# A change to a kernel

A Trainium2 kernel in raw Bass. Each change is traced through the code before it is run; then its result is given, and at the end why.

## The inputs

From the reference program:

~~~python
D_MODEL = 2048
BATCH = 1
SEQ = 256
DEPTH = 1
GLA_HEADS = 4
GLA_DK = (D_MODEL // 2) // GLA_HEADS
GLA_DV = D_MODEL // GLA_HEADS
GLA_GATE_RANK = 16
GLA_GATE_NORMALIZER = 16.0
GLA_CHUNK = 64
MLA_HEADS = 16
MLA_Q_RANK = D_MODEL // 4
MLA_KV_RANK = 512
MLA_NOPE = 128
MLA_ROPE = 64
MLA_V = 128
ROPE_THETA = 10000.0
Q_BLOCK = 128
FFN_HIDDEN = ((8 * D_MODEL // 3 + 255) // 256) * 256
NORM_EPS = 1e-6
N_MOD = 6
IN_WIDTHS = (GLA_HEADS * GLA_DK, GLA_HEADS * GLA_DK, GLA_HEADS * GLA_DV, GLA_HEADS * GLA_DV,
             GLA_GATE_RANK, MLA_Q_RANK, MLA_KV_RANK, MLA_ROPE, D_MODEL, D_MODEL)
IN_TOTAL = sum(IN_WIDTHS)
DEPTH_2 = 2
HEAD_DIM = 128
RET_HEADS = 6
RET_W = RET_HEADS * HEAD_DIM
RET_CHUNK = 128
DIFF_HEADS = 4
DIFF_QK = HEAD_DIM // 2
DIFF_W = DIFF_HEADS * HEAD_DIM
LRU_W = 768
LRU_BLOCKS = 8
LRU_BW = LRU_W // LRU_BLOCKS
CONV_W = 4
LRU_C = 8.0
D_MIX = RET_W + DIFF_W + LRU_W
D_IN = sum(SPLIT_SIZES)
EPS = 1e-6
_drawn_inputs = setup_inputs
def setup_inputs(seed=0):
    out = dict(first_inputs(seed))
    for name, value in second_inputs(seed + 1).items():
        if name != "x":
            out[name + "_2"] = value
    return out
def setup_inputs(seed=0):
    import zlib
    import numpy as np
    out = dict(_drawn_inputs(seed))
    spreads = {}
    factors = {'norm_mix_g': 5.543,
     'gla_onorm_g': 8.0,
     'mla_q_norm_g': 8.0,
     'mla_kv_norm_g': 8.0,
     'norm_ffn_g': 4.69,
     'lru_ba_2': 49.81,
     'lru_bx_2': 25.188}
    for name, (base, spread) in spreads.items():
        noise = np.random.default_rng([zlib.crc32(name.encode()), seed]).standard_normal(out[name].shape)
        drawn = base * np.exp(spread * noise) if base else spread * noise
        out[name] = __import__('jax').numpy.asarray(drawn.astype(out[name].dtype))
    for name, factor in factors.items():
        out[name] = (out[name] * factor).astype(out[name].dtype)
    return out
~~~

## The kernel

This version passes the check below. Parts that the changes do not touch are left out, as marked.

~~~python
import math
from contextlib import ExitStack
import numpy as np
import concourse.bass as bass
from concourse import mybir
F32 = mybir.dt.float32
F32R = mybir.dt.float32r
I32 = mybir.dt.int32
ACT = mybir.ActivationFunctionType
ALU = mybir.AluOpType
AX_X = mybir.AxisListType.X
P = 128
S = 256
# ... lines 14 to 63 left out
        tok = (t * P + i)[:, None]
# ... lines 65 to 83 left out
class Queue:
    def __init__(self, sem):
        self.sem, self.items, self.count, self.met = sem, [], 0, {}
    def unmet(self, after):
        need = {}
        stack = list(after)
        while stack:
            t = stack.pop()
            if t is None:
# ... lines 93 to 95 left out
            elif t[1] > self.met.get(t[0].name, 0):
                need[t[0].name] = (t[0], max(t[1], need.get(t[0].name, t)[1]))
        for name, t in need.items():
            self.met[name] = t[1]
        return list(need.values())
# ... lines 101 to 129 left out
    def get(self):
        i = self.n % len(self.aps)
        assert not self.held[i]
        self.n += 1
        self.held[i] = True
        return i, self.aps[i], self.free[i]
# ... lines 136 to 138 left out
def kernel_body(nc, I, CST, LVL, MSK, out, dbg=None):
    with ExitStack() as ctx:
        program(nc, ctx, I, CST, LVL, MSK, out, dbg)
def program(nc, ctx, I, CST, LVL, MSK, out, dbg):
# ... lines 143 to 163 left out
    RAW = take("raw", [NRAW, 2, 512])
# ... lines 165 to 189 left out
    if dbg is not None:
# ... lines 191 to 210 left out
    def a_fn(o, i, fn, *after, scale=1.0, bias=None, accum=None):
        kw = {"scale": scale}
        if bias is not None:
            kw["bias"] = bias
        if accum is not None:
            kw["accum_out"] = accum
        return act(lambda e: e.activation(o, i, fn, **kw), *after)
    def a_copy(o, i, *after, scale=None):
        if scale is None:
# ... lines 220 to 223 left out
    def ts(o, i, s1, s2, op0, op1, *after):
        if s2 is None:
# ... lines 226 to 229 left out
    def split(hi, lo, src, scale, *after):
        a = a_copy(hi, src, *after, scale=scale)
        if scale is None:
            d = tt(lo, src, hi.bitcast(F32), ALU.subtract, a, *after)
        else:
            d = stt(lo, src, scale, hi.bitcast(F32), ALU.mult, ALU.subtract, a, *after)
        return [a, d]
    def split_bank(parts, *after):
        a = [a_copy(hi, src, *after, scale=scale) for hi, lo, src, scale in parts]
        return a + [stt(lo, src, scale, hi.bitcast(F32), ALU.mult, ALU.subtract, a, *after) for hi, lo, src, scale in parts]
    def rsqrt(dst, ss, n, *after):
        d = ts(dst, ss, 1.0 / n, EPS, ALU.mult, ALU.add, *after)
        return pool(lambda e: e.tensor_tensor(dst, dst, cst[:, C_HALF:C_HALF + 2][:, 0:dst.shape[1]], ALU.pow), d, first)
    def dump(name, ap, *toks):
        if dbg is not None and name in dbg:
# ... lines 245 to 264 left out
    def row_load(rows, r0, ap, n):
        src = ap.rearrange("(r p) -> r p", p=P)
        c_first.add(sp, lambda e: e.dma_start(rows[r0:r0 + n, :], src))
# ... lines 268 to 283 left out
    def do_dma(n):
# ... lines 285 to 287 left out
        for dst, src in c["src"]:
            o = raw_at(s, c["kn"])[:, :, dst]
            raw_sem[s].add(sp, lambda e, o=o, src=src: e.dma_start(o, src), raw_free[s])
# ... lines 291 to 305 left out
    def run_ahead(n):
        while st["prep"] < min(n + LOOK + 1, len(chunks)):
            while st["dma"] < len(chunks) and raw_last[raw_slot(st["dma"])] < st["prep"]:
# ... lines 309 to 322 left out
    def drain(*gens):
        for g in gens:
            while g in side:
# ... lines 326 to 328 left out
    def gemm(name, wsrc, K, N, stat_of, evac, pre=None, order=None, turned=False, kn=2):
        order = order or tuple(range(0, K, kn))
        job = {"turned": turned, "kn": kn,"name": name, "N": N, "K": K, "stat": stat_of, "evac": evac, "pre": pre, "kind": "gemm", "chunks": [], "order": order}
        for k in order:
            job["chunks"].append({"kind": "w", "kn": kn, "first": False, "N": N * kn // 2, "src": wsrc(k)})
# ... lines 334 to 338 left out
    def ada(b):
        w = I["ada_w"][0]
        job = {"kind": "ada", "b": b, "chunks": []}
        for k in range(0, KD, 2):
            job["chunks"].append({"kind": "ada", "kn": 2, "first": b < 8, "N": 512, "src": [(slice(0, 512), cols(w, k, b * 512, 512))]})
        return job
    tok = {}
# ... lines 346 to 351 left out
    def first_loads():
# ... lines 353 to 368 left out
        for n, name in enumerate(("positions", "positions_2")):
            src = I[name].rearrange("o (t p) -> p (o t)", p=P)
            c_first.add(sp, lambda e, n=n, src=src: e.dma_start(posi[:, 2 * n:2 * n + 2], src, allow_slow_non_contiguous=True))
        for n, name in enumerate(("q1", "k1", "q2", "k2")):
            src = I[f"diff_lambda_{name}_2"].partition_broadcast(P)
            c_first.add(sp, lambda e, n=n, src=src: e.dma_start(lamv[:, :, n, :], src))
# ... lines 375 to 403 left out
    def tables():
# ... lines 405 to 426 left out
        for l in range(2):
            junk = w1(f"junk{l}", 57 + l, [2, 64])
            ds = []
            for n in range(2):
                ds.append(dve(lambda e, n=n, l=l, junk=junk: e.tensor_tensor_reduce(
# ... lines 432 to 434 left out
            aa.append(a_fn(lamc[:, l, 2:4], lamc[:, l, 0:2], ACT.Exp, ds))
# ... lines 436 to 446 left out
        while "loga" not in tok:
# ... lines 448 to 458 left out
    GM = w1("gm", 16, [D])
    GF = w1("gf", 48, [D])
    def ada_block(job):
# ... lines 462 to 469 left out
        if v in (2, 5):
            t = mm(bk[:, :], ones, acc[:, s, 0, :], True, True, d, first, fr, inc=True)
            dst = GM if v == 2 else GF
            a = a_copy(dst[:, jb * 512:(jb + 1) * 512], bk[:, :], t, tok["mla_ok" if v == 2 else "ffn_ok"])
# ... lines 474 to 519 left out
    def ada_first_unit(job, ci):
# ... lines 521 to 529 left out
        src, col = raw_at(c["raw"]), cact[:, 0, :]
        if ci == 0:
            d = ts(acc[:, s, 0, :], src[:, 0, :], col[:, k:k + 1], None, ALU.mult, None, c["here"], t_c, acc_free[s])
        else:
            d = stt(acc[:, s, 0, :], src[:, 0, :], col[:, k:k + 1], acc[:, s, 0, :], ALU.mult, ALU.add, c["here"], job["acc"])
        job["acc"] = [d]
        if ci % 4 == 3:
            t = stt(acc[:, s, 0, :], src[:, 1, :], col[:, k + 1:k + 2], acc[:, s, 0, :], ALU.mult, ALU.add, c["here"], d)
            job["acc"] = [t]
        else:
            t = mm(gp[2 + s][0:1, :], col[:, k + 1:k + 2], src[:, 1, :], ci == 0, False, c["here"], t_c, row_bank_free[s], inc=True)
# ... lines 541 to 545 left out
    def ada_unit(job, ci):
# ... lines 547 to 555 left out
        for kk in range(2):
            k = 2 * ci + kk
            src, o = RAW[:, c["raw"], kk, :], acc[:, s, 0, :]
            if k == 0:
                d = ts(o, src, cact[:, 0, k:k + 1], None, ALU.mult, None, c["here"], t_c, acc_free[s])
            else:
                d = stt(o, src, cact[:, 0, k:k + 1], o, ALU.mult, ALU.add, c["here"], job["tok"])
# ... lines 563 to 566 left out
    def gemm_unit(job, ci):
# ... lines 568 to 580 left out
        if job["turned"]:
# ... lines 582 to 587 left out
            for kk in range(kn):
                k = job["order"][ci] + kk
                hh, hl, need = job["stat"](k)
                for n, o in enumerate(banks):
                    fs = slice(n * P, n * P + o.shape[0])
                    mm(o, wh[:, kk, fs], hh, k == 0, False, need, c["ready"], gp_free[g])
                    mm(o, wl[:, kk, fs], hh, False, False)
                    last = mm(o, wh[:, kk, fs], hl, False, k == K - 1, inc=(kk == kn - 1 and n == len(banks) - 1))
        else:
            banks = [gp[2 * g][:, 0:N], gp[2 * g + 1][:, 0:N]]
            for kk in range(2):
                k = 2 * ci + kk
                hh, hl, need = job["stat"](job["order"][ci] + kk)
                for t, o in enumerate(banks):
                    tk = slice(t * P, (t + 1) * P)
                    mm(o, hh[:, tk], WHI[:, w, kk, 0:N], k == 0, False, need, c["ready"], gp_free[g])
# ... lines 604 to 611 left out
    def first_norm(j):
        yield
        need = [xn, tok[f"mod0_{j}"], tok[f"mod1_{j}"]]
        yield from norm_T(X, modc[:, 1, :], modc[:, 0, :], need, hraw, hraw_free, [], range(4 * j, 4 * j + 4, 2))
# ... lines 616 to 619 left out
    def norm_T(src, a_col, b_col, need, hr, hr_free, free, ks):
        for k in ks:
            i, bk, fr = tp.get()
            for n in range(2):
                for t in range(2):
                    t_ = tr(bk[:, (2 * n + t) * P:(2 * n + t + 1) * P], src[:, t, (k + n) * P:(k + n + 1) * P], P,
                            need, fr, inc=(n == 1 and t == 1))
            tok["turned"] = t_
            if b_col is None:
                r = split_bank([(HH[:, k + n, :], HL[:, k + n, :], bk[:, n * S:(n + 1) * S], a_col[:, k + n:k + n + 1]) for n in range(2)],
                               t_, need, free)
                tp.put(i, r)
            else:
                s = (k // 2) % 2
                ds = [a_fn(hr[:, s, n, :], bk[:, n * S:(n + 1) * S], ACT.Identity, t_, need, hr_free[s], scale=a_col[:, k + n:k + n + 1],
                           bias=b_col[:, k + n:k + n + 1]) for n in range(2)]
                tp.put(i, ds)
                yield
                r = split(HH[:, k:k + 2, :], HL[:, k:k + 2, :], hr[:, s, :, :], None, ds, free)
# ... lines 639 to 641 left out
    def Hs(k):
        while h_tok[k] is None:
# ... lines 644 to 662 left out
    STG = [w1(f"stg{i}", 69 + 4 * i, [2, 512]) for i in range(2)]
# ... lines 664 to 670 left out
    def stage(ps, t, scale=None, fn=ACT.Copy):
# ... lines 672 to 674 left out
        r = [a_copy(STG[s][:, n, 0:N], ps[n], t, stg_free[s], scale=None if scale is None else scale[:, n:n + 1]) for n in range(2)]
        return s, r
    first_w = []
    def lvl_loads():
        need = tok["h_done"]
        c_lvl.add(pool, lambda e: e.dma_start(LV[:, :, :], LVL.rearrange("p (l t) -> p l t", l=NLVL)), need)
        c_lvl.add(pool, lambda e: e.dma_start(MK[:, :, :], MSK.rearrange("p (l t) -> p l t", l=NMASK)), need)
        c_gk.add(pool, lambda e: e.dma_start(GKW[64:80, :], I["gla_gk_w"][0]), need)
        c_gk.add(pool, lambda e: e.dma_start(GKW[80:81, :], I["gla_gk_b"]), need)
# ... lines 684 to 689 left out
    def gk_gen(pgt, krf):
        while "exps" not in tok:
# ... lines 692 to 716 left out
        while "rope" not in tok:
# ... lines 718 to 734 left out
    def ev_T(dst, f0, key):
        def ev(ps, t):
            r = [a_copy(dst[:, f0 + n, :], ps[n], t, tok["h_done"]) for n in range(2)]
# ... lines 738 to 746 left out
    def gkw_done():
        while "gkw_free" not in tok:
# ... lines 749 to 756 left out
    def levels():
        need = [tok["loga"], tok["qt"], tok["kt"], c_lvl.token()]
# ... lines 759 to 762 left out
        for lv in range(9):
            for half in range(2):
                fb0 = 4 * half
                if lv < 8:
                    e_tok = []
                    for p in range(2):
                        i, bk, fr = tp.get()
                        for n in range(2):
                            for t in range(2):
                                fb = fb0 + 2 * p + n
                                wl = lv if lv < 7 else (7 if t == 0 else 8)
                                t1 = mm(bk[:, (2 * n + t) * P:(2 * n + t + 1) * P], LOGA[:, t, fb * P:(fb + 1) * P], LV[:, wl, :],
                                        True, True, need, fr, inc=(n == 1 and t == 1))
# ... lines 776 to 780 left out
                    if lv < 7:
                        d1 = tt(QF[:, :, :], QT[:, fb0:fb0 + 4, :], FF[:, :, :], ALU.mult, e_tok, qk_free, need)
                        d2 = tt(KF[:, :, :], KT[:, fb0:fb0 + 4, :], FF[:, :, :], ALU.mult, e_tok, qk_free, need)
                    else:
                        d1 = tt(QF[:, :, P:S], QT[:, fb0:fb0 + 4, P:S], FF[:, :, P:S], ALU.mult, e_tok, qk_free, need)
                        d2 = tt(KF[:, :, 0:P], KT[:, fb0:fb0 + 4, 0:P], FF[:, :, 0:P], ALU.mult, e_tok, qk_free, need)
# ... lines 787 to 790 left out
                else:
                    qk = need
# ... lines 793 to 826 left out
    def gla_gen():
        while "loga" not in tok or len(tok.get("qt", [])) < 8 or len(tok.get("kt", [])) < 8:
            yield
        yield from levels()
        while len(tok.get("v", [])) < 8:
            yield
        done = []
        for h in range(4):
            for t in range(2):
# ... lines 836 to 845 left out
                while len(tok.get("sg", [])) < 2 * (h + 1):
# ... lines 847 to 867 left out
    def ev_lat(name, gain):
        def ev(ps, t):
# ... lines 870 to 877 left out
            def gen():
                yield
                while "gla_done" not in tok:
# ... lines 881 to 896 left out
    M = at("m", x_off, [4, 2, 512])
# ... lines 898 to 906 left out
    def ev_ygla(j):
        def ev(ps, t):
            s, r = tok["sga"]
            ds = [tt(M[:, j, n, :], ps[n], STG[s][:, n, :], ALU.mult, t, r, tok["v_free"]) for n in range(2)]
            stg_free[s] = ds
            tok.setdefault("m", []).extend(ds)
            if j == 3:
                tok["ogfree"] = [t]
            return ds
# ... lines 916 to 950 left out
        d = tt(sx[:, :], bk[:, 0:384], cst[:, C_MB:C_MB + 384], ALU.add, t1, sxf)
        mx, nm, sm, rc = scol(2), scol(2), scol(2), scol(2)
        cut = [slice(0, P), slice(P, 384)]
        m = [dve(lambda e, n=n: e.tensor_reduce(mx[:, n:n + 1], sx[:, cut[n]], AX_X, ALU.max), d) for n in range(2)]
        d1 = ts(nm, mx, -scale, None, ALU.mult, None, m)
        a = [a_fn(sx[:, cut[n]], sx[:, cut[n]], ACT.Exp, d, d1, bias=nm[:, n:n + 1], scale=scale, accum=sm[:, n:n + 1]) for n in range(2)]
        return d, a, sm, rc, cut
    def pair_gen(p, qtok, kvtok):
        s = p % 2
        kv, QS = KV[s], QSS[s]
        while p and f"scored{p - 1}" not in tok:
            yield
        c_ = COS[:, :, 0:32].unsqueeze(2).broadcast_to([P, 2, 2, 32])
        s_ = SIN[:, :, 0:32].unsqueeze(2).broadcast_to([P, 2, 2, 32])
        q1, q2 = QS[:, :, :, 128:160], QS[:, :, :, 160:192]
        d1 = tt(RR[:, :, :, 0:32], q1, c_, ALU.mult, qtok, tok["rope"], pair_free[0])
        d2 = tt(RR[:, :, :, 32:64], q2, c_, ALU.mult)
        d3 = tt(RB[:, :, :, 0:32], q2, s_, ALU.mult)
        d4 = tt(RB[:, :, :, 32:64], q1, s_, ALU.mult)
        d5 = tt(RR[:, :, :, 0:32], RR[:, :, :, 0:32], RB[:, :, :, 0:32], ALU.subtract, d1, d3)
        d6 = tt(RR[:, :, :, 32:64], RR[:, :, :, 32:64], RB[:, :, :, 32:64], ALU.add, d2, d4)
        i, bk, fr = tp.get()
        for h in range(2):
            for t in range(2):
                t1 = tr(bk[:, (2 * h + t) * P:(2 * h + t + 1) * P], QS[:, t, h, 0:P], P, qtok, fr, inc=(h == 1 and t == 1))
        aq = a_copy(QNT[:, :, :], bk[:, :].rearrange("p (a b) -> p a b", a=2), t1, pair_free[0])
        tp.put(i, aq)
        yield
        i, bk, fr = tp.get()
        for h in range(2):
            for t in range(2):
                t1 = tr(bk[:, (2 * h + t) * P:(2 * h + t + 1) * P], kv[:, t, h, 0:P], P, kvtok, fr, inc=(h == 1 and t == 1))
        ak = a_copy(KNT[:, :, :], bk[:, :].rearrange("p (a b) -> p a b", a=2), t1, pair_free[0])
        tp.put(i, ak)
        yield
        i, bk, fr = tp.get()
        for t in range(2):
            t1 = tr(bk[:, t * P:(t + 1) * P], RR[:, t, :, :].rearrange("p a b -> p (a b)"), P, d5, d6, fr, inc=(t == 1))
        ar = a_copy(QRT[:, :], bk[:, 0:S], t1, pair_free[0])
        tp.put(i, ar)
        qs_free[s] = [t1, d1, d2, d3, d4]
        yield
        yield
        while p and f"turned{p - 1}" not in tok:
            yield
        parts = []
        for h in range(2):
            i, bk, fr = tp.get()
            r0 = 64 * h
            for t in range(2):
                c0, n = (0, P) if t == 0 else (P, S)
                mm(bk[:, c0:c0 + n], QNT[:, h, t * P:(t + 1) * P], KNT[:, h, 0:n], True, False, aq, ak, ar, tok["krt"], fr)
                t1 = mm(bk[:, c0:c0 + n], QRT[r0:r0 + 64, t * P:(t + 1) * P], KRT[r0:r0 + 64, 0:n], False, True, inc=(t == 1))
            parts.append(softmax_rows(bk, t1, SX[h], sx_free[h] + tok["mla_ok"], MSCALE))
            tp.put(i, parts[h][0])
            yield
        pair_free[0] = [t1]
        tok[f"scored{p}"] = True
        sm = []
        for h, (d, a, total, rc, cut) in enumerate(parts):
            r = dve(lambda e, rc=rc, total=total: e.reciprocal(rc, total), a)
            sm.append([ts(SX[h][:, cut[n]], SX[h][:, cut[n]], rc[:, n:n + 1], None, ALU.mult, None, r) for n in range(2)])
            yield
        yield
        pt = []
        for h in range(2):
            i, bk, fr = tp.get()
            for n in range(3):
                t1 = tr(bk[:, (0, 1, 2)[n] * P:(n + 1) * P], SX[h][:, n * P:(n + 1) * P], P, sm[h], fr, inc=(n == 2))
            sx_free[h] = [t1]
            a = a_copy(PT[h][:, :], bk[:, 0:384], t1, pt_free[h], tok["mla_ok"])
            tp.put(i, a)
            pt.append(a)
# ... lines 1024 to 1029 stand in the diff
            mm(bk[:, c0:c0 + S], kv[:, 0, h, P:2 * P], PT[h][:, 0:S], True, False, pt[h], kvtok, fr)
            t1 = mm(bk[:, c0 + P:c0 + S], kv[:, 1, h, P:2 * P], PT[h][:, S:384], False, True, inc=True)
# ... lines 1032 to 1040 stand in the diff
        tp.put(i, r)
        tok.setdefault("ot", {})[p] = r
        yield
    def ot_stat(k):
        o = OTA if k < 8 else OTB
        while k // 2 not in tok.get("ot", {}):
            step()
        return o[0][:, k % 8, :], o[1][:, k % 8, :], tok["ot"][k // 2]
    def ev_gb(j):
        def ev(ps, t):
            r = [a_fn(SGB[:, j, n, :], ps[n], ACT.Sigmoid, t, tok["sg_free"]) for n in range(2)]
            tok.setdefault("sgb", []).append(r)
            if j == 3:
                tok["h_free"] = [t]
            return r
        return ev
    MT = [(w1("mtah", 24, [8, S], F32R), w1("mtal", 36, [8, S], F32R)), (w1("mtbh", 68, [8, S], F32R), w1("mtbl", 44, [8, S], F32R))]
    def ev_ymla(j):
        def ev(ps, t):
            if j == 0:
                tok["pairs_done"] = everything()
            ds = []
            for n in range(2):
                d = tt(SGB[:, j, n, :], SGB[:, j, n, :], ps[n], ALU.mult, t, tok["sgb"][j])
                ds.append(tt(M[:, j, n, :], M[:, j, n, :], SGB[:, j, n, :], ALU.add, d, tok["m"]))
            def gen():
                yield
                for h in range(2):
                    k = 4 * j + 2 * h
                    i, bk, fr = tp.get()
                    for n in range(2):
                        for q in range(2):
                            t1 = tr(bk[:, (2 * n + q) * P:(2 * n + q + 1) * P], M[:, j, q, (2 * h + n) * P:(2 * h + n + 1) * P], P, ds, fr,
                                    inc=(n == 1 and q == 1))
                    o = MT[k // 8]
                    r = split(o[0][:, k % 8:k % 8 + 2, :], o[1][:, k % 8:k % 8 + 2, :], bk[:, :].rearrange("p (a b) -> p a b", a=2), None,
                              t1, tok["pairs_done"])
                    tp.put(i, r)
                    tok.setdefault("mt", {})[k] = r
                    tok["m_read"] = [t1]
                    yield
            gens[f"mt{j}"] = launch(gen())
            return ds
        return ev
    def mt_stat(k):
        o = MT[k // 8]
        while k // 2 * 2 not in tok.get("mt", {}):
            step()
        return o[0][:, k % 8, :], o[1][:, k % 8, :], tok["mt"][k // 2 * 2]
    XR = [w1(f"xr{i}", 56 + 4 * i, [2, 512]) for i in range(2)]
    XJ = w1("xj", 76, [512])
    x_cols = I["x"].rearrange("o (t p) (j n) -> p (o t) j n", p=P, n=512)
    xr_free = [[], []]
    xss = [scol(8), scol(8)]
    xj_tok = [None]
    def ev_xo(j):
        def ev(ps, t):
            s = j % 2
            lt = c_xr[s].add(pool, lambda e: e.dma_start(XR[s][:, :, :], x_cols[:, :, j, :]), xr_free[s], tok["sgb_free"])
            ds = []
            for n in range(2):
                xs = X[:, n, j * 512:(j + 1) * 512]
                d = tt(xs, ps[n], GM[:, j * 512:(j + 1) * 512], ALU.mult, t, tok["gate2"], tok["m_read"])
                ds.append(d)
                d = tt(xs, xs, XR[s][:, n, :], ALU.add, d, lt)
                tok.setdefault("x2", []).append(d)
                xr_free[s] = [d]
                xj_tok[0] = a_fn(XJ[:, :], xs, ACT.Square, d, xj_tok[0], tok["pairs_done"], accum=xss[0][:, 4 * n + j:4 * n + j + 1])
            if j == 3:
                h_tok[:] = [None] * KD
                launch(ffn_norm())
            return ds
        return ev
    def row_norm(xss_, need):
        ss, rs = scol(2), scol(2)
        ds = [dve(lambda e, n=n: e.reduce_sum(ss[:, n:n + 1], xss_[:, 4 * n:4 * n + 4], AX_X), need) for n in range(2)]
        return rs, rsqrt(rs, ss, D, ds)
# ... lines 1118 to 1122 left out
    SL = [w1(f"sl{i}", 56 + 4 * i, [2, S]) for i in range(2)]
    hraw2 = w1("hraw2", 64, [2, 2, S])
    def ffn_norm():
# ... lines 1126 to 1129 left out
        need = []
        def scale(j):
            cj = slice(j * 512, (j + 1) * 512)
            need.append([ts(XN[:, t, cj], X[:, t, cj], rs[:, t:t + 1], None, ALU.mult, None, a, tok["x2"], free) for t in range(2)])
        scale(0)
        for j in range(4):
            for pair, _ in enumerate(norm_T(XN, modc[:, 3, :], modc[:, 2, :], [need[j], tok[f"mod3_{j}"], tok[f"mod4_{j}"]], hraw2, hr_free,
# ... lines 1137 to 1141 left out
        tok["xn_free"] = [tok["turned"]]
        tok["gfb"] = c_gb.add(pool, lambda e: e.dma_start(GFB[:, :], I["final_norm_g"].partition_broadcast(P)), tok["ffn_ok"])
    f_cnt = [0]
    def ev_fg(ps, t):
        s = f_cnt[0] % 2
        f_cnt[0] += 1
        r = [a_fn(SL[s][:, n, :], ps[n], ACT.Silu, t, sl_free[s], tok["ffn_ok"]) for n in range(2)]
        tok["sl"] = (s, r)
        return r
    sl_free = [[], []]
    a_tok = {}
    def ev_fu(k0):
        def ev(ps, t):
            s, r = tok["sl"]
            ds = [tt(SL[s][:, n, :], SL[s][:, n, :], ps[n], ALU.mult, t, r) for n in range(2)]
            a_tok[k0] = sl_free[s] = split(AH[:, k0:k0 + 2, :], AL[:, k0:k0 + 2, :], SL[s][:, :, :], None, ds, tok["a_free"], tok["xn_free"])
            return ds
        return ev
    def a_stat(k):
        while k // 2 * 2 not in a_tok:
            step()
        return AH[:, k, :], AL[:, k, :], a_tok[k // 2 * 2]
    def later_T(gen):
        yield
        yield from gen
    x3j = w1("x3j", 64, [512])
    def ev_dn(half, j):
        def ev(ps, t):
            ds = []
            for n in range(2):
                xs = X[:, n, j * 512:(j + 1) * 512]
                d = tt(YD[:, n, :], ps[n], GF[:, j * 512:(j + 1) * 512], ALU.mult, t, tok["gate5"], yd_free[0])
                ds.append(d)
                d = tt(xs, xs, YD[:, n, :], ALU.add, d, tok["xn_free"], tok["x2"])
                yd_next.append(d)
                tok.setdefault("x3", []).append(d)
                if half == 1:
                    xj_tok[0] = a_fn(x3j[:, :], xs, ACT.Square, d, xj_tok[0], tok["ffn_ok"], accum=xss[1][:, 4 * n + j:4 * n + j + 1])
            yd_free[0] = list(yd_next)
            del yd_next[:]
            if j == 3:
                tok["a_free"] = [t]
            if half == 1:
                if j == 0:
                    h_tok[:] = [None] * KD
                launch(later_T(norm_T(X, cact[:, 1, :], None, [tok["x3"][-2:], d_fp], None, None, tok["h_read"], range(4 * j, 4 * j + 4, 2))))
                if j == 3:
                    launch(layer_first())
            return ds
        return ev
    YD = w1("yd", 72, [2, 512])
    yd_free, yd_next = [[]], []
    for b in (4, 0, 5, 1, 6, 2, 7, 3):
        jobs.append(ada(b))
    gkr_src = lambda k: [(slice(0, 64), cols(w_in, k, o_kr, 64)), (slice(64, 80), cols(w_in, k, o_gk, 16))]
    gemm("gk", gkr_src, KD, 80, Hs, ev_gk, turned=True)
    for j in range(4):
        gemm("q", wcols(w_in, o_q + 256 * j, 256, kn=4), KD, 256, Hs, ev_T(QT, 2 * j, "qt"), turned=True, kn=4)
    for j in range(4):
        gemm("k", wcols(w_in, o_k + 256 * j, 256, kn=4), KD, 256, Hs, ev_T(KT, 2 * j, "kt"), turned=True, kn=4)
    def pre_v():
        gens["gla"] = launch(gla_gen())
    for j in range(4):
        gemm("v", wcols(w_in, o_v + 512 * j, 512), KD, 512, Hs, ev_v(j), pre=pre_v if j == 0 else None)
    for j in range(4):
        gemm("g", wcols(w_in, o_g + 512 * j, 512), KD, 512, Hs, ev_g(j))
    gemm("cq", wcols(w_in, o_cq, 512), KD, 512, Hs, ev_lat("q", G_QN))
    gemm("ckv", wcols(w_in, o_ckv, 512), KD, 512, Hs, ev_lat("k", G_KVN))
    def pre_ygla():
        drain(gens["gla"])
    for j in range(4):
        gemm("ga", wcols(w_in, o_ga + 512 * j, 512), KD, 512, Hs, ev_ga(j),
             pre=(lambda: drain(gens["latq"], gens["latk"])) if j == 0 else None)
        gemm("ygla", wcols(I["gla_wo"][0], 512 * j, 512), KD, 512, og_stat, ev_ygla(j), pre=pre_ygla if j == 0 else None)
# ... lines 1216 to 1228 stand in the diff
    def pre_wout():
        tok["sgb_free"] = everything()
    for j in range(4):
        gemm("wout", wcols(I["w_out"][0], 512 * j, 512), KD, 512, mt_stat, ev_xo(j), pre=pre_wout if j == 0 else None)
    ffw, ffd = I["ffn_w_in"][0], I["ffn_w_down"][0]
    for half, (j0, j1) in enumerate(((0, 12), (12, 22))):
        for j in range(j0, j1):
            gemm("fg", wcols(ffw, 256 * j, 256, kn=4), KD, 256, Hs, ev_fg, pre=a_tok.clear if j == j0 else None, turned=True, kn=4)
            gemm("fu", wcols(ffw, FH + 256 * j, 256, kn=4), KD, 256, Hs, ev_fu(2 * (j - j0)), turned=True, kn=4)
        for j in range(4):
            gemm("dn", wcols(ffd, 512 * j, 512, k0=2 * j0), 2 * (j1 - j0), 512, a_stat, ev_dn(half, j),
                 pre=(lambda half=half: tok.update(h_read=[pe.now()])) if j == 0 and half == 1 else None)
    MXH = w2("mxh", 0, [KD, S], F32R)
    MXL = w2("mxl", 16, [KD, S], F32R)
    LXT = w2("lxt", 32, [6, 260])
    XC = w2("xc", 38.25, [6, S])
    LA = w2("la", 44.25, [3, S])
    LI = w2("li", 47.25, [3, S])
    DQT = w2("dqt", 32, [4, S])
    DKT = w2("dkt", 44.25, [4, S])
    DV = w2("dv", 48.25, [2, 512])
    DG = w2("dg", 52.25, [2, 512])
    WA = w2("wa", 56.25, [2, 14, P])
    RQT = w2("rqt", 56.25, [6, S])
    RKT = w2("rkt", 62.25, [6, S])
    RAT = [w2("rat0", 68.25, [384]), w2("rat1", 90.25, [384])]
    DSX = [w2(f"dsx{i}", 91.75 + 1.5 * i, [384]) for i in range(2)]
    DPT = w2("dpt", 94.75, [384])
    RV = w2("rv", 70.25, [2, 768])
    RG = w2("rg", 76.25, [2, 768])
    ST2 = [w2(f"st2{i}", 82.25 + 4 * i, [2, 512]) for i in range(2)]
    Y = w2("y", 32, [2, D])
    GP = w2("gpost", 56.25, [D])
    YJ = w2("yj", 70.25, [512])
    pieces, pairs = [], []
    for n in range(4):
        a0, a1 = 96 * n, 96 * n + 96
        cuts = [(max(a0, P * m), min(a1, P * m + P), m) for m in range(3) if max(a0, P * m) < min(a1, P * m + P)]
        for r0, r1, kt in cuts:
            for c0, c1, mt in cuts:
                if (kt, mt) not in pairs:
                    pairs.append((kt, mt))
                pieces.append((n, r0 - a0, r1 - a0, c0 - a0, c1 - a0, r0 - P * kt, c0 - P * mt, (kt, mt)))
    pairs.sort(key=lambda x: (x[1], x[0]))
    assert len(pairs) == 7
    def post_norm_start(l):
        free = everything()
        z = pool(lambda e: e.memset(WA[:, :, :, :], 0.0), free)
        for w, name in enumerate(("lru_wa_2", "lru_wx_2")):
            for n, r0, r1, c0, c1, pr, pc, pair in pieces:
                slot = pairs.index(pair)
                src = I[name][l, n:n + 5:4, r0:r1, c0:c1].rearrange("b r c -> r b c")
                dst = WA[pr:pr + r1 - r0, w, slot:slot + 8:7, pc:pc + c1 - c0]
                c_wa.add(pool, lambda e, dst=dst, src=src: e.dma_start(dst, src), z)
        tok["wa"] = [c_wa.token(), z]
    def layer_first():
        while any(x is None for x in h_tok):
            yield
        rs, a = row_norm(xss[1], [xj_tok[0]])
        ss = scol(8)
        xt, q = [], [None, None]
        for j in range(4):
            cj = slice(j * 512, (j + 1) * 512)
            for t in range(2):
                d = stt(X[:, t, cj], X[:, t, cj], rs[:, t:t + 1], GFB[:, cj], ALU.mult, ALU.mult, a, tok["x3"], tok["gfb"], tok["turned"])
                xt.append(d)
                q[t] = a_fn(XQ[:, t, :], X[:, t, cj], ACT.Square, d, q[t], tok["ffn_ok"], accum=ss[:, 4 * t + j:4 * t + j + 1])
            yield
        tok["x"] = xt
        layer_start(0, ss, q, rs)
    def layer_start(l, ss, need, rs1):
        rs2, a = row_norm(ss, need)
        if rs1 is not None:
            a = tt(rs2, rs2, rs1, ALU.mult, a)
# ... lines 1303 to 1309 left out
        tok["l_ok"] = everything()
        st2_free[0], st2_free[1] = tok["l_ok"], tok["l_ok"]
# ... lines 1312 to 1317 left out
    def stage2(ps, t, fn=None):
# ... lines 1319 to 1322 left out
        r = [a_fn(ST2[s][:, n, 0:N], ps[n], fn or ACT.Identity, t, st2_free[s], tok["rs_tok"], scale=tok["rs"][:, n:n + 1]) for n in range(2)]
        return s, r
    def after(*names):
        for n in names:
            while n not in lay or lay[n] in side:
                yield
    def ev_lx(l, half):
        def ev(ps, t):
            layer_ready(l)
            s, r = stage2(ps, t)
            def gen():
                yield
                z = dve(lambda e: e.memset(LXT[:, 3 * half:3 * half + 3, 0:3], 0.0), tok["l_ok"])
                aa = []
                for m in range(3):
                    i, bk, fr = tp.get()
                    for q in range(2):
                        t1 = tr(bk[:, q * P:(q + 1) * P], ST2[s][:, q, m * P:(m + 1) * P], P, r, fr, inc=(q == 1))
                    a = a_copy(LXT[:, 3 * half + m, 3:3 + S], bk[:, 0:S], t1, tok["l_ok"])
                    tp.put(i, a)
                    aa.append(a)
                st2_free[s] = [t1]
                yield
                for m in range(3):
                    mt = 3 * half + m
                    w = [gr(R_CW + 24 * l + 6 * j + mt) for j in range(4)]
                    d = ts(XC[:, mt, :], LXT[:, mt, 0:S], w[0], gr(R_CB + 6 * l + mt), ALU.mult, ALU.add, aa[m], z, gains, tok["l_ok"])
                    for j in range(1, 4):
                        d = stt(XC[:, mt, :], LXT[:, mt, j:j + S], w[j], XC[:, mt, :], ALU.mult, ALU.add, d)
                    tok[f"xc{mt}"] = d
                    yield
                if half == 1:
                    lay["lru"] = launch(lru_gen(l))
            st2_owner[s] = lay[f"lx{half}"] = launch(gen())
            return r
        return ev
    def lru_gen(l):
        for hb in range(2):
            m0 = 3 * hb
            xc = [tok[f"xc{m0 + m}"] for m in range(3)]
            x3 = XC[:, m0:m0 + 3, :]
            r_ = LXT[:, m0:m0 + 3, 0:S]
            sg = []
            for w, (dst, row) in enumerate(((r_, R_BA), (LI[:, :, :], R_BX))):
                for m in range(3):
                    i, bk, fr = tp.get()
                    ks = [kt for kt, mt in pairs if mt == m]
                    for n, kt in enumerate(ks):
                        t1 = mm(bk[:, 0:S], WA[:, w, 7 * hb + pairs.index((kt, m)), :], XC[:, m0 + kt, :], n == 0, n == len(ks) - 1,
                                xc, tok["wa"], fr, inc=(n == len(ks) - 1))
                    a = a_fn(dst[:, m, :], bk[:, 0:S], ACT.Sigmoid, t1, xc, tok["l_ok"], lay.get("li_free"),
                             bias=gr(row + 6 * l + m0 + m))
                    tp.put(i, a)
                    sg.append(a)
                yield
            yield
            ea, et = [], []
            for m in range(3):
                ci = 6 * l + m0 + m
                ea.append(a_fn(LA[:, m, :], r_[:, m, :], ACT.Exp, sg, tok["clam"], tok["l_ok"], lay.get("la_free"), scale=clam[:, 0, ci:ci + 1]))
            for m in range(3):
                ci = 6 * l + m0 + m
                et.append(a_fn(r_[:, m, :], r_[:, m, :], ACT.Tanh, ea, scale=clam[:, 2, ci:ci + 1]))
            d1 = tt(LI[:, :, :], LI[:, :, :], x3, ALU.mult, sg)
            d2 = tt(x3, LA[:, :, :], LA[:, :, :], ALU.mult, ea, d1, t1)
            d3 = stt(x3, x3, 1.0, r_, ALU.add, ALU.mult, et, d2)
            yield
            a = a_fn(x3, x3, ACT.Sqrt, d3)
            d4 = tt(LI[:, :, :], LI[:, :, :], x3, ALU.mult, a, d1)
            sc = []
            for m in range(3):
                sc.append(dve(lambda e, m=m, m0=m0: e.tensor_tensor_scan(XC[:, m0 + m, :], LA[:, m, :], LI[:, m, :], 0.0, ALU.mult, ALU.add),
                              d4, ea))
            lay["la_free"] = lay["li_free"] = sc
            tok.setdefault("lruh", {})[hb] = sc
            yield
        tok["lru_done"] = everything()
    def ev_lg(l, half):
        def ev(ps, t):
            layer_ready(l)
            s, r = stage2(ps, t, ACT.Silu)
            def gen():
                yield
                yield from after("lru")
                for m in range(3):
                    mt = 3 * half + m
                    i, bk, fr = tp.get()
                    for q in range(2):
                        t1 = tr(bk[:, q * P:(q + 1) * P], ST2[s][:, q, m * P:(m + 1) * P], P, r, fr, inc=(q == 1))
                    d = tt(XC[:, mt, :], XC[:, mt, :], bk[:, 0:S], ALU.mult, t1, tok["lruh"][half])
                    tp.put(i, d)
                    tok["mx"][10 + mt] = split(MXH[:, 10 + mt, :], MXL[:, 10 + mt, :], XC[:, mt, :], None, d, tok["l_ok"])
                st2_free[s] = [t1]
# ... lines 1416 to 1423 stand in the diff
            v = src[:, t, 0:nh * 2 * hd].rearrange("p (h a d) -> p h a d", h=nh, a=2)
            w = dst[:, t, 0:nh * 2 * hd].rearrange("p (h a d) -> p h a d", h=nh, a=2)
            d1 = tt(w[:, :, 0, :], v[:, :, 1, :], s_, ALU.mult, need, tok["rope"])
            d2 = tt(w[:, :, 1, :], v[:, :, 0, :], s_, ALU.mult)
            d3 = tt(v[:, :, 0, :], v[:, :, 0, :], c_, ALU.mult, d1, d2)
# ... lines 1429 to 1435 stand in the diff
            layer_ready(l)
            s, r = stage2(ps, t)
# ... lines 1438 to 1445 stand in the diff
                    m = min(2, nt - k)
                    i, bk, fr = tp.get()
                    for n in range(m):
                        for q in range(2):
                            c0 = (k + n) * P
                            t1 = tr(bk[:, (2 * n + q) * P:(2 * n + q + 1) * P], ST2[s][:, q, c0:c0 + P], P, ds, fr,
                                    inc=(n == m - 1 and q == 1))
                    a = a_copy(dst[:, f0 + k:f0 + k + m, :], bk[:, 0:m * S].rearrange("p (a b) -> p a b", a=m), t1, ds)
                    tp.put(i, a)
                    tok[key].append(a)
                    k += m
                    yield
                st2_free[s] = [t1]
            st2_owner[s] = lay[name] = launch(gen())
            return r
        return ev
    def layer_ready(l):
        while tok.get("layer") != l:
            step()
    def ev_keep(l, dst, c0, key, fn, wait_for=()):
        def ev(ps, t):
            layer_ready(l)
            for w in wait_for:
                while w not in lay or lay[w] in side:
                    step()
            need = [tok[w + "_done"] for w in wait_for]
            N = ps[0].shape[1]
            r = [a_fn(dst[:, n, c0:c0 + N], ps[n], fn, t, tok["l_ok"], need, tok["rs_tok"], scale=tok["rs"][:, n:n + 1]) for n in range(2)]
            tok[key].extend(r)
            return r
        return ev
    def ret_gen(l, which):
        yield from after("rq0", "rq1", "rk0", "rk1")
        at_free = []
        normed = {}
        for h in range(which, 6, 2):
            i, bk, fr = tp.get()
            mm(bk[:, 0:S], RKT[:, h, 0:P], RQT[:, h, :], True, True, tok["rqt"], tok["rkt"], fr)
            t1 = mm(bk[:, S:384], RKT[:, h, P:S], RQT[:, h, P:S], True, True, inc=True)
            d1 = stt(RAT[which][:, 0:S], bk[:, 0:S], cst[:, C_GINV + h:C_GINV + h + 1], cst[:, C_RM:C_RM + S], ALU.mult, ALU.mult, t1, at_free,
                     tok["lru_done"])
            d2 = stt(RAT[which][:, S:384], bk[:, S:384], cst[:, C_GINV + 6 + h:C_GINV + 7 + h], cst[:, C_RM + S:C_RM + 384], ALU.mult, ALU.mult,
                     t1, at_free)
            tp.put(i, d1, d2)
            yield
            yield
            i, bk, fr = tp.get()
            vc = slice(h * P, (h + 1) * P)
            mm(bk[:, 0:P], RAT[which][:, 0:P], RV[:, 0, vc], True, True, d1, d2, tok["rv"], fr)
            mm(bk[:, P:S], RAT[which][:, P:S], RV[:, 0, vc], True, False)
            t1 = mm(bk[:, P:S], RAT[which][:, S:384], RV[:, 1, vc], False, True, inc=True)
            at_free = [t1]
            ss, rs = scol(2), scol(2)
            a = [a_fn(RV[:, t, vc], bk[:, t * P:(t + 1) * P], ACT.Square, t1, scale=cst[:, C_GI + 6 * t + h:C_GI + 6 * t + h + 1],
                      accum=ss[:, t:t + 1]) for t in range(2)]
            a = rsqrt(rs, ss, 128, a)
            dg_ = tt(rs, rs, cst[:, C_GI + h:C_GI + 12:6], ALU.mult, a)
            normed[h] = [a_copy(RV[:, t, vc], bk[:, t * P:(t + 1) * P], dg_, a, scale=rs[:, t:t + 1]) for t in range(2)]
            tp.put(i, normed[h])
            yield
        while len(tok["rg"]) < 4:
            yield
        for h in range(which, 6, 2):
            vc = slice(h * P, (h + 1) * P)
            d = tt(RG[:, :, vc], RG[:, :, vc], RV[:, :, vc], ALU.mult, normed[h], tok["rg"])
            yield
            i, bk, fr = tp.get()
            for t in range(2):
                t1 = tr(bk[:, t * P:(t + 1) * P], RG[:, t, vc], P, d, fr, inc=(t == 1))
            r = split(MXH[:, h, :], MXL[:, h, :], bk[:, 0:S], None, t1, tok["l_ok"])
            tp.put(i, r)
            tok["mx"][h] = r
            yield
        lay[f"retdone{which}"] = True
        if lay.get("retdone0") and lay.get("retdone1"):
            tok["gp"] = c_gb.add(pool, lambda e: e.dma_start(GP[:, :], I["post_norm_g_2"][l].partition_broadcast(P)), everything())
    def diff_gen(l):
        yield from after("dq", "dk")
        sxf, ptf = [[], []], [[]]
        for h in range(4):
            pr = []
            for c in range(2):
# ... lines 1528 to 1533 left out
                pr.append(softmax_rows(bk, t1, DSX[c], sxf[c] + [tok["l_ok"]], 0.125))
# ... lines 1535 to 1541 left out
            ds = []
            for n in range(2):
                d = ts(DSX[1][:, cut[n]], DSX[1][:, cut[n]], rc1[:, n:n + 1], None, ALU.mult, None, a1, dl)
                ds.append(stt(DSX[0][:, cut[n]], DSX[0][:, cut[n]], rc0[:, n:n + 1], DSX[1][:, cut[n]], ALU.mult, ALU.add, a0, r0_, d))
            sxf[1] = list(ds)
# ... lines 1547 to 1549 left out
            for n in range(3):
                t1 = tr(bk[:, n * P:(n + 1) * P], DSX[0][:, n * P:(n + 1) * P], P, ds, fr, inc=(n == 2))
            sxf[0] = [t1]
            pt = DPT
            a = a_copy(pt[:, :], bk[:, 0:384], t1, ptf[0], tok["l_ok"])
# ... lines 1555 to 1557 left out
            while len(tok["dv"]) < 2 or len(tok["dg"]) < 2:
# ... lines 1559 to 1568 left out
            ds = [stt(DG[:, t, vc], bk[:, t * P:(t + 1) * P], rs[:, t:t + 1], DG[:, t, vc], ALU.mult, ALU.mult, a, tok["dg"]) for t in range(2)]
            tp.put(i, ds)
# ... lines 1571 to 1573 left out
            for t in range(2):
                t1 = tr(bk[:, t * P:(t + 1) * P], DG[:, t, vc], P, ds, fr, inc=(t == 1))
            r = split(MXH[:, 6 + h, :], MXL[:, 6 + h, :], bk[:, 0:S], lamc[:, l, 6:7], t1, tok["l_ok"], tok[f"lam{l}"])
# ... lines 1577 to 1579 left out
    def mx_stat(k):
        while k not in tok["mx"]:
# ... lines 1582 to 1715 left out
def kernel(**inputs):
    import numpy as _np
    import concourse.bacc as _bacc
    from concourse import mybir as _mybir
    from concourse.bass_utils import run_bass_kernel_spmd as _run
# ... lines 1721 to 1734 left out
~~~

## The check

Each version is built for the chip and then run in the instruction-level simulator with its race detector on. The run must end, and the outputs must be finite and agree with the reference within bounds. A version can fail by a data race, a semaphore race, a deadlock, NaN or inf, wrong values, a read of memory that it has not written, or a refusal by the build. The simulator fills memory that was never written with NaN and refuses most reads of bytes that still belong to an earlier tile. The race detector takes semaphore waits and drains, with what follows from them, as order. Queue order serves between TensorE's matmuls and transposes, except in the row-tile case below; on another engine it does not order a compute instruction's write after an earlier compute instruction's read, whatever the distance. It also counts as data races, when nothing orders them, two engines on one PSUM bank and 32-partition quadrant, reads included; two matmuls from different row tiles of one tiling mode into one bank and quadrant; and two Pool instructions in which different Q7 cores both read or both write the same 16 partitions, the cores being counted from each operand's start partition. A wait on an engine's compute instruction covers its earlier compute instructions. Most reads of SBUF or PSUM bytes last written under another tensor's name are refused, padding included.

## Change 1, to the kernel above

~~~diff
--- before.py
+++ after.py
@@ -1024,6 +1024,8 @@
         tok[f"turned{p}"] = True
         yield
         yield
+        while p >= 4 and "h_free" not in tok:
+            yield
         i, bk, fr = tp.get()
         for h in range(2):
             c0 = h * S
@@ -1032,9 +1034,6 @@
             pt_free[h] = [t1]
         kv_free[s] = [t1]
         o = OTA if p < 4 else OTB
-        if p >= 4:
-            while "h_free" not in tok:
-                yield
         free = tok["ogfree"] if p < 4 else tok["h_free"]
         kt = slice(2 * p % 8, 2 * p % 8 + 2)
         r = split(o[0][:, kt, :], o[1][:, kt, :], bk[:, :].rearrange("p (a b) -> p a b", a=2), None, t1, free)
@@ -1216,13 +1215,14 @@
     def pre_q0():
         drain(gens["latq"], gens["latk"])
         tok["mla_ok"] = everything()
+    GB_AFTER = {0: 0, 1: 1, 3: 2, 5: 3}
     for p in range(8):
         gemm("uq", wcols(I["mla_wuq"][0], 384 * p, 384), 4, 384, lat_stat("q"), ev_q(p), pre=pre_q0 if p == 0 else
              (lambda p=p: drain(gens[f"pair{p - 2}"]) if p >= 2 else None))
         gemm("ukv", wcols(I["mla_wukv"][0], 512 * p, 512), 4, 512, lat_stat("k"), ev_kv(p))
-        if p % 2 == 1 or p < 2:
-            j = {0: 0, 1: 1, 3: 2, 5: 3}.get(p)
-            if j is not None:
+        if p in GB_AFTER:
+            j = GB_AFTER[p]
+            if True:
                 gemm("gb", wcols(w_in, o_gb + 512 * j, 512), KD, 512, Hs, ev_gb(j))
     for j in range(4):
         gemm("ymla", wcols(I["mla_wo"][0], 512 * j, 512), KD, 512, ot_stat, ev_ymla(j))
@@ -1416,8 +1416,7 @@
             st2_owner[s] = lay[f"lg{half}"] = launch(gen())
             return r
         return ev
-    def rope2(src, dst, nh, hd, tab, need):
-        out_ = []
+    def rope2(src, dst, nh, hd, tab, need, out_):
         for t in range(2):
             c_ = COS[:, t, tab:tab + hd].unsqueeze(1).broadcast_to([P, nh, hd])
             s_ = SIN[:, t, tab:tab + hd].unsqueeze(1).broadcast_to([P, nh, hd])
@@ -1429,7 +1428,7 @@
             d4 = tt(v[:, :, 1, :], v[:, :, 1, :], c_, ALU.mult, d1, d2)
             out_.append(tt(v[:, :, 0, :], v[:, :, 0, :], w[:, :, 0, :], ALU.subtract, d3))
             out_.append(tt(v[:, :, 1, :], v[:, :, 1, :], w[:, :, 1, :], ALU.add, d4))
-        return out_
+            yield
     RSCR = w2("rscr", 90.25, [2, 0 + 1]) if False else None
     def ev_rope(l, dst, f0, nt, nh, hd, tab, key, name, wait_for):
         def ev(ps, t):
@@ -1438,8 +1437,8 @@
             def gen():
                 yield from after(*wait_for)
                 scr = dst[:, f0:f0 + nt, :].rearrange("p a b -> p (a b)").rearrange("p (t n) -> p t n", t=2)
-                ds = rope2(ST2[s], scr, nh, hd, tab, [r, tok["l_ok"], [tok[w + "_done"] for w in wait_for if w + "_done" in tok]])
-                yield
+                ds = []
+                yield from rope2(ST2[s], scr, nh, hd, tab, [r, tok["l_ok"], [tok[w + "_done"] for w in wait_for if w + "_done" in tok]], ds)
                 yield
                 k = 0
                 while k < nt:
~~~

### Trace

1. The diff, hunk by hunk.
- Hunk 1, `pair_gen`: the build-time spin on `"h_free"` is placed before the last `tp.get()`. It touches the PSUM ring `tp` and the emission order of the PV matmuls for p = 4..7.
- Hunk 2: the same spin is removed from between those matmuls and `split` into `OTB`.
- Hunk 3: the condition for the `gb` gemms is rewritten with `GB_AFTER`. It touches the job list.
- Hunks 4 and 5: `rope2` becomes a generator, appends to a passed list `out_`, and yields after each `t`. It touches `ST2[s]`, `scr` inside `dst`, and DVE order.
- Hunk 6: `ev_rope` calls it with `yield from` and drops one bare `yield`.

2. Hunk 3 by hand. The old test `p % 2 == 1 or p < 2` admits p = 0, 1, 3, 5, 7, and the map gives j = 0, 1, 2, 3, None. The new test admits p = 0, 1, 3, 5 with j = 0, 1, 2, 3. The job list is identical: uq0, ukv0, gb0, uq1, ukv1, gb1, uq2, ukv2, uq3, ukv3, gb2, uq4, ukv4, uq5, ukv5, gb3, uq6, and so on.

3. Can the moved spin last for ever at build time? `tok["h_free"] = [t]` is set in `ev_gb(3)`, and gb3 follows ukv5. The first drain of pair 4 is `drain(gens[f"pair{p - 2}"])` in the `pre` of uq6, after gb3 in the list. When a job's evac runs relative to the next `pre` is in left-out lines. The old spin also stood before the end of pair 4's generator, on the same key, so the drain needs exactly what it needed before. Does gb3 depend on something now delayed? Its `stat` is `Hs` and its evac waits on `tok["sg_free"]`; neither comes from the pair's tail. `scored{p}` and `turned{p}` are set above both spin positions, so the gating of later pairs is unchanged.

4. The ring `tp`. Before, pair 4 held its bank through the spin, with `assert not self.held[i]` able to fire on a wrap. Now `tp.get()`, the four matmuls, `split` and `tp.put(i, r)` run with no `yield` between them. The matmuls still wait on `fr`. One held slot fewer exists during the spin.

5. The later `pt_free[h] = [t1]`. The suspicion: pair 5 overwrites `PT[h]` before pair 4's PV matmuls are emitted, waiting on pair 3's token only. Pair 5 may start its scores once `turned4` is set. From there it passes these yields: h = 0, h = 1, two in the `sm` loop, one bare. It then runs `a_copy(PT[h][:, :], bk[:, 0:384], t1, pt_free[h], ...)`. Nothing on that path tests `h_free`. Pair 4 formerly emitted its PV matmuls two steps after `turned4`, ahead of those five yields. Now it emits them only after `h_free` exists. So the question is whether pair 5 reaches the `PT` copy before `ev_gb(3)` runs.

6. Counting pair 5's path. It is launched at the earliest from `ev_kv(5)`; the launch line is left out. Its yields before the `PT` copy: after QNT, after KNT, two after QRT, two in the scores, two in `sm`, one bare. That is 9 steps at least. gb3 has K = `KD` = 16 and kn = 2, so 8 chunks, and it directly follows ukv5. If `step()` runs once per chunk and no other job's chunks are merged in between, at most 8 steps fall between `ev_kv(5)` and `ev_gb(3)`. After 8 advances pair 5 stands at its 8th yield, in the `sm` loop. The 9th advance takes it to the bare yield, and the 10th emits the `PT` copy. With `h_free` set after the 8th, pair 4 emits its matmuls on the 9th and sets `pt_free`. The margin is one or two steps. With two steps per chunk, pair 5 would overwrite `PT` first: pair 4 would then multiply by pair 5's probabilities. The step rate lies in left-out lines, so the printed lines do not settle this. Pair 5 is also held by `scored4` and `turned4`. Pair 4 starts only two short jobs earlier (uq5 and ukv5, 2 chunks each, K = 4), which can only delay pair 5.

7. Adding that delay. Pair 4 starts at ukv4's evac, 4 chunks before pair 5, and sets `turned4` on its 10th advance at the earliest. At one step per chunk that is about the 6th step of gb3. Pair 5 needs `turned4` and then five more yields, so its `PT` copy falls at step 11 or later, past the 8 chunks of gb3. This corrects step 6's margin upward, to about three steps. Pair 4 itself reaches the spin on its 12th advance, about gb3's 8th step, so the spin is short or empty. Pairs 6 and 7 find `h_free` present.

8. The later `kv_free[s] = [t1]`. Pair 4 uses `KV[0]`; the next writer is ukv6's evac. The `pre` of uq6 drains pair 4 first, so `kv_free[0]` is current by then. `qs_free[s]` is set early in the generator and is not moved.

9. `rope2`, trips t = 0 and t = 1. Each trip emits `d1`..`d4` and two appended results, with the same operands and waits. `d1` waits on `need` and `tok["rope"]` on both trips. `d2` carries no wait but follows `d1` in the DVE queue; the Trainium skill (PSUM — Partial Sum Buffer) states that VectorE's queue is strict FIFO. `d3` and `d4` overwrite `v` after waiting on `d1, d2`. Other DVE work can now come between the trips, not inside one. `need` is built once, at the call, from `r`, `l_ok` and the `_done` tokens.

10. `ds` at its use. `ds = []` is filled with four tokens before `yield from` returns. The transposes `tr(..., ds, fr, ...)` and `a_copy(dst[...], ..., t1, ds)` come after one more `yield`, so they see all four. The last reads of the scratch `w` are those four instructions, and the copy onto `dst` waits on `ds`. The yields go from 2 to 3.

11. Does the longer generator expose `ST2[s]` or `scr`? `st2_owner[s] = lay[name] = launch(gen())` marks the slot as owned; the use of `st2_owner` in `stage2` is left out. `st2_free[s] = [t1]` is still set at the end. `after(...)` holds `ret_gen` and `diff_gen` until these generators leave `side`, whatever their length. `scr` is `dst[:, f0:f0 + nt, :]`, private to the job. `tok["lru_done"] = everything()` precedes any rope that names it, through `after(*wait_for)`. A second caller of `rope2` would break on the new argument; the diff changes one call and none other is printed.

12. Weighing. Hunk 3 changes nothing, the rope hunks keep every wait, and the ring is eased. The riskiest access is pair 5's copy into `PT[h]` against pair 4's delayed matmuls. It is closed by `pt_free[h] = [t1]` being set first, which follows from `while p and f"turned{p - 1}" not in tok` plus five yields against 8 chunks of gb3, at a step rate not printed. If the rate were higher, wrong values would be the failure. The forecast is a pass.

Verdict before the run: it passes the check (chance of passing: 80 in 100).

### Result

The version failed with a data race.

~~~text
RaceCondition: Single-core race (core 0)
WRITE(pt0_119) without proper synchronization with prior op READ(pt0_119) which is PE instruction #3875, but this WRITE is only synchronized with PE instructions through #3858.
Prior Instruction I-7771 :  PE Matmult out=[dt.float32@tp2_set+128:[[512, 128], [1, 128]]] in=[dt.float32@pt0_119_set+256:[[384, 128], [1, 128]], dt.float32@kv0_117_set+640:[[1024, 128], [1, 128]]] start_tensor_calc=False stop_tensor_calc=True tile_size=(128, 128) tile_position=(0, 0)  update:S[q_pe]++1
Current Instruction I-20766 : ACT Activation wait:S[q_pe]>=448 out=[dt.float32@pt0_119_set:[[384, 128], [1, 384]]] in=[dt.float32@tp0_set:[[512, 128], [1, 384]], 0, 1, 0] func=ActivationFunctionType.Copy  update:S[q_act]++1
~~~

## Trying a fix

Step 5's suspicion holds; steps 7 and 12 dismissed it wrongly. PE #3875 reads `pt0_119` at +256 and `kv0_117` at +640, so it is the second PV matmul of an even pair, h = 0. The ACT write waits for q_pe>=448, PE #3858. Likely count: #3858 ends pair 5's h = 0 transposes, #3859 to #3861 are h = 1, #3862 to #3873 one `gb` chunk (12 matmuls), then pair 4's PV. Pair 5's copy was thus emitted while `pt_free[0]` held pair 3's token. The spin moved ahead of pair 4's matmuls set this off. While successive pairs share `PT[h]`, a repair must keep the next pair's `PT` copies behind those matmuls' emission, for both h. A flag set there does so and keeps the spin's new place; delaying `turned` would also hold the scores.

~~~diff
--- before.py
+++ after.py
@@ -1013,4 +1013,6 @@
             yield
         yield
+        while p and f"pv{p - 1}" not in tok:
+            yield
         pt = []
         for h in range(2):
@@ -1034,4 +1036,5 @@
             pt_free[h] = [t1]
         kv_free[s] = [t1]
+        tok[f"pv{p}"] = True
         o = OTA if p < 4 else OTB
         free = tok["ogfree"] if p < 4 else tok["h_free"]
~~~

When `pv4` exists, both `pt_free` entries hold pair 4's PV tokens, so pair 5's copies wait on them. The new spin holds no `tp` bank, and the drains finish pair 4 before they need pair 5, so no cycle appears in the printed lines. `SX` stays guarded by `turned`. What remains is a second fault hidden behind this one, in the `rope2` interleaving or a left-out line; that risk is small. Chance of passing: 89 in 100.

The patched version passed the check.

The pass confirms that holding the `PT` copies behind `pv{p-1}` removes this race; it does not confirm the chunk count, which rests partly on left-out lines and was marked likely. The patch cures the fault and keeps the moved spin. While pair 4 spins, pair 5 cannot go on to its `PT` stage. The patched version was not run on a chip.

## Why change 1 failed

A write on another engine must be ordered after the earlier read by waits or drains, or by what follows from them; the rule comes from the message and the check. In the passing kernel pair p set `pt_free[h] = [t1]` two advances after `turned{p}`, while pair p+1 needed five yields before its copy. That kept the token current without a flag.

A chip would be exposed too: the Trainium skill (Trainium Architecture — The Big Picture) states that engines synchronize only through semaphores, so pair 4 could multiply by pair 5's probabilities (not run).

The trace in hindsight. Step 7 dismissed the hazard of step 5: "At one step per chunk ... so the spin is short or empty". Step 6 had conceded that the rate was not printed, yet step 12 called the access "closed". The printed code shows that the old guard, two advances against five yields, needed no rate, only that a step advances both generators (`step` is left out), and that nothing on pair 5's path tests `h_free`.

Step 12's "wrong values would be the failure" is false, as is the certainty of step 6's "would then multiply by pair 5's probabilities". With a stale `pt_free[h]` neither access waits on the other, so the detector reports a race; in the run the read came first.

Step 7's "past the 8 chunks of gb3" did not hold in the run: pair 5's copy was emitted before `h_free` released pair 4. Its count by chunks omits the `ada` chunks that left-out lines merge in between the gemms' chunks, each with a `step()` of its own.

To carry over. When a build-time spin moves above the line that refreshes a free token such as `pt_free[h]`, check whether a flag set before the spin already releases the next writer of that buffer. If only an unprinted step rate separates them the access is not closed, and a stale token leaves read and write unordered unless another wait orders them, which is a race.
